# A change to a kernel

A Trainium2 kernel in raw Bass. Each change is traced through the code before it is run; then its result is given, and at the end why.

## The inputs

From the reference program:

~~~python
D_MODEL = 1024
BATCH = 1
SEQ = 512
DEPTH = 1
CHUNK = 64
EPS = 1e-6
A_HEADS = 8
A_HEAD_DIM = 64
A_WIDTH = A_HEADS * A_HEAD_DIM
A_LEFT_CHUNKS = 8
A_MAX_REL = 128
B_HEADS = 8
B_KEY_DIM = 64
B_VAL_DIM = 64
B_KWIDTH = B_HEADS * B_KEY_DIM
B_VWIDTH = B_HEADS * B_VAL_DIM
C_HEADS = 8
C_Q_RANK = 256
C_KV_RANK = 128
C_NOPE = 64
C_ROPE = 32
C_V = 64
C_WIDTH = C_HEADS * C_V
C_QBLOCK = 128
ROPE_BASE = 10000.0
N_BRANCH = 3
BRANCH_WIDTH = 512
D_FF = 4 * D_MODEL
IN_SPLIT_SIZES = (A_WIDTH, A_WIDTH, A_WIDTH,
                  B_KWIDTH, B_KWIDTH, B_VWIDTH, B_VWIDTH,
                  C_Q_RANK, C_KV_RANK, C_ROPE,
                  N_BRANCH * D_MODEL)
IN_COLS = sum(IN_SPLIT_SIZES)
DEPTH_2 = 2
Q_BLOCK = 128
N_MIXERS = 2
SB_HEADS = 16
SB_HEAD_DIM = D_MODEL // SB_HEADS
DIFF_HEADS = 8
DIFF_HEAD_DIM = D_MODEL // (2 * DIFF_HEADS)
DIFF_V_DIM = 2 * DIFF_HEAD_DIM
ROPE_THETA = 500000.0
ROT_DIM = DIFF_HEAD_DIM // 4
D_FF_2 = -(-8 * D_MODEL // (3 * 256)) * 256
def setup_inputs(seed=0):
    out = dict(first_inputs(seed))
    for name, value in second_inputs(seed + 1).items():
        if name != "x":
            out[name + "_2"] = value
    return out
def setup_inputs(seed=0):
    import zlib
    import numpy as np
    out = dict(_drawn_inputs(seed))
    spreads = {}
    factors = {'rel_bias': 3.809,
     'mla_q_norm_g': 8.0,
     'mla_kv_norm_g': 7.627,
     'attn_norm_2': 3.023,
     'q_norm_2': 8.0,
     'k_norm_2': 8.0,
     'lambda_q1_2': 4.648,
     'lambda_k1_2': 3.596,
     'lambda_q2_2': 3.644,
     'lambda_k2_2': 8.0,
     'sub_norm_2': 28.834,
     'ffn_norm_2': 3.21}
    for name, (base, spread) in spreads.items():
        noise = np.random.default_rng([zlib.crc32(name.encode()), seed]).standard_normal(out[name].shape)
        drawn = base * np.exp(spread * noise) if base else spread * noise
        out[name] = __import__('jax').numpy.asarray(drawn.astype(out[name].dtype))
    for name, factor in factors.items():
        out[name] = (out[name] * factor).astype(out[name].dtype)
    return out
~~~

## The kernel

This version passes the check below. Parts that the changes do not touch are left out, as marked.

~~~python
from contextlib import ExitStack
import numpy as np
import concourse.bass as bass
from concourse import mybir
ALU = mybir.AluOpType
ACT = mybir.ActivationFunctionType
F32 = mybir.dt.float32
F32R = mybir.dt.float32r
U32 = mybir.dt.uint32
I32 = mybir.dt.int32
AX = mybir.AxisListType.X
P = 128
T = 512
# ... lines 14 to 85 left out
def interleave(main, side, ratio, ahead=True):
    owed, m, s = 0.0, True, True
    while m or s:
        rest = []
        if m:
            t = next(main, None)
            m = t is not None
            if m:
                products, rest = t
                yield products, []
                if not ahead:
                    yield [], rest
                    rest = []
        owed += ratio
        while s and (owed >= 1 or not m):
            owed -= 1
            t = next(side, None)
            s = t is not None
            if s:
                yield t, rest
                rest = []
        yield [], rest
class Unit:
    def __init__(self, kind, w, k0, nk, c0, ncol, src, ev, **arg):
        self.kind, self.w, self.k0, self.nk, self.c0, self.ncol = kind, w, k0, nk, c0, ncol
        self.src, self.ev, self.arg = src, ev, arg
        self.n = ncol // P if kind == "rows" else 4
        self.chunks, self.banks = [], []
        self.done, self.act, self.dve, self.scaled = ([0] * self.n for _ in range(4))
        self.sig = self.tile = 0
# ... lines 116 to 122 left out
def rows(w, k0, nk, c0, ncol, src, ev, **arg):
    return Unit("rows", w, k0, nk, c0, ncol, src, ev, **arg)
# ... lines 125 to 147 stand in the diff
        self.g, self.P2, self.P1 = g, ((0, 1, 2), (0, 1, 2, 3))[g], ((3, 4), (4, 5))[g]
        self.PT = (("F8",) * 4, ("F8", "F0") * 2)[g]
    def X(self, i):
# ... lines 151 to 153 left out
    def i(self, i):
        return 16 * self.g + i + 1
# ... lines 156 to 167 left out
class Plan:
    def __init__(self):
        self.steps, self.chunks, self.later, self.brought, self.lows = [], [], [], set(), []
        self.banks, self.turn, self.ups = (0, 1, 2, 3), 0, []
        self.make()
        self.count()
    def add(self, *step):
        self.steps.append(step)
# ... lines 176 to 187 left out
    def low(self):
        out, self.lows = self.lows, []
        return out
# ... lines 191 to 220 left out
        if u.ev in ("bq", "bg"):
            self.defer(1, "ev2", u)
        return steps
    def heads(self, u):
# ... lines 225 to 231 left out
    def dense(self, units, more=None):
        n = 0
        for u in units:
            self.place(u)
            if u.kind == "rows":
                pieces = [(0, j * u.nk + k, j * u.nk + k + 2) for j in range(u.n) for k in range(0, u.nk, 2)]
            else:
                pieces = [(i, a, a + 2) for i in range(4) for a in range(0, 8, 2)]
            for piece in pieces:
                tick = self.low() + self.due() + (more or {}).get(n, [])
                n += 1
                if u.kind == "rows" and piece[2] % u.nk == 0:
                    tick += self.ready(u, piece[2] // u.nk - 1)
                if u.kind == "cols" and piece[2] == 8:
                    tick += self.split(u.chunks[piece[0]] + 2)
                    if piece[0] == 3:
                        tick.append(("ev", u))
                        if u.ev == "dq":
                            self.heads(u)
                yield [("mm", u, *piece)], tick
        rest = self.due(True)
        if rest:
            yield [], rest
    def run(self, ticks):
        for t in ticks:
# ... lines 257 to 263 stand in the diff
            yield [("df", d, n)]
            if n >= 8 and n % 4 == 0:
# ... lines 266 to 271 left out
    def hgrn(self):
        for _ in range(7):
# ... lines 274 to 279 left out
        ends = []
# ... lines 281 to 308 left out
        for _ in range(4):
# ... lines 310 to 314 left out
        second, a = steps(1), ATTN["C0"]
# ... lines 316 to 328 left out
    def out(self, w, k0, nk, src, norm=None, **arg):
        ncol = 1024 // nk
        return [rows(w, k0, nk, c0, ncol, src, "out", m=c0 // P, norm=norm, **arg) for c0 in range(0, D, ncol)]
# ... lines 332 to 338 stand in the diff
        uB += [rows(win, 0, 8, 3072 + j * P, P, h0, "bg", j=j, wk=4 + j) for j in range(4)]
        uF = [cols(win, 2560, 512, h0, "vcopy", to="F0"), cols(win, 2048, 512, h0, "bf")]
        uGA = self.gate_up(0, "yA")
        uC = [cols(win, 3584, 416, h0, "c")]
# ... lines 343 to 352 left out
        for idx, ff, e, norm in ((0, ff2a, 4, 4), (1, ff2b, 6, None)):
            for c in range(6):
                up, k0, nj, f = [], max(4 * c - 2, 0), 4 if c else 2, 8 + 6 * idx + c
                self.f_tile.append(tile)
                for j in range(nj):
                    c0, wk = (k0 + j) * P, (k0 + j) % 8
                    gate = rows(("w_gate_2", idx), 0, 8, c0, P, ("h", e), "fgate", wk=wk)
# ... lines 360 to 376 left out
        self.uA, self.uB, self.uF, self.uGA, self.uC, self.uGB, self.uGC, self.uO = uA, uB, uF, uGA, uC, uGB, uGC, uO
# ... lines 378 to 402 left out
                more[5] = [("column", v)]
            return more
# ... lines 405 to 416 stand in the diff
        self.run(self.dense(uF[1:]))
        self.banks = (0, 1)
        recurrence = list(self.hgrn())
        self.run(interleave(self.dense(uGA, {i: [("bf", uF[1], i)] for i in range(4)}), iter(recurrence[:-4]), 49 / 48, False))
# ... lines 421 to 461 left out
    def count(self):
        mm = act = dve = sig = xp = scaled = 0
        self.chunk_done = [0] * len(self.chunks)
        self.x_added = {}
        for step in self.steps:
            if step[0] == "mm":
                _, u, i, a, b = step
# ... lines 469 to 471 left out
                if u.kind == "cols" and i < 3 and b == 8:
                    mm += 1
                    self.chunk_done[u.chunks[i]] = mm
                if u.kind == "cols" and i == 3 and a >= 4:
                    mm += 2
                    u.done[a - 4], u.done[a - 3] = mm - 1, mm
                    self.chunk_done[u.chunks[3]] = mm
# ... lines 479 to 490 stand in the diff
                    elif u.ev in ("vcopy", "c", "dq"):
                        act, dve = act + j % 2, dve + 1 - j % 2
                    elif u.ev == "fgate":
# ... lines 494 to 503 left out
            elif step[0] == "bf":
                _, u, i = step
# ... lines 506 to 512 left out
        self.x_at = {}
        for e, units in (("out", self.uO), ("fin", self.ff1[7][1]), ("S", self.uoS[1]), ("F", self.ff2a[5][1]),
                         ("D", self.uoD[1]), ("E", self.ff2b[5][1])):
            for u in units:
                for j in range(u.n):
                    self.x_at[e, u.arg["m"] + j] = u.dve[j]
# ... lines 519 to 532 stand in the diff
    yb_h yb_l
    c_n c_u c_t c_tc c_rp c_qs c_qa c_qp c_kt c_kta c_ktd c_ks c_ka c_kd c_kp
    sb_z sb_m sb_e sb_l sb_p sb_sp sb_u sb_w sb_ws sb_o sb_yh sb_yl
    dn_tb dn_q dn_s dn_r dn_o dn_p dt_t dt_a""".split()
class Once:
    def __init__(self, e, S):
        self.e, self.S, self.seen = e, S, {}
    def wait_ge(self, name, n):
        if n > self.seen.get(name, 0):
            self.seen[name] = n
            self.e.wait_ge(self.S[name], n)
class Memory:
    def __init__(self, nc, ctx):
        def sb(n, w, dt=F32):
            return ctx.enter_context(nc.sbuf_tensor(n, [P, w], dt))
        self.x = sb("x", 8 * T)
        self.hh, self.hl = sb("hh", 8 * T, F32R), sb("hl", 8 * T, F32R)
        self.raw = [sb(f"raw{i}", 1024) for i in range(2)]
        self.wh, self.wl = [], []
        for i in range(2):
            self.wh.append(sb(f"wh{i}", 1024, F32R))
            self.wl.append(sb(f"wl{i}", 1024, F32R))
        self.R = [sb(f"R{i}", 2048, F32R) for i in range(4)]
        self.F = {f"F{i}": sb(f"F{i}", 2048) for i in range(9)}
        self.W = [sb(f"W{i}", T) for i in range(9)]
        self.st = sb("st", 22 * 8)
        self.misc, self.pos = sb("misc", 204), sb("posn", 8, I32)
        self.C, self.G = sb("C", NCONST), sb("G", NG)
        self.ps = ctx.enter_context(nc.psum_tensor("ps", [P, 8 * T], F32))
        self.bank = [self.ps[:, i * T:(i + 1) * T] for i in range(8)]
    def const(self, n, w=P):
        return self.C[:, CX[n]:CX[n] + w]
    def gain(self, n, i=0, w=1):
        return self.G[:, GX[n] + i:GX[n] + i + w]
    def f4(self, n):
        return self.F[n][:].rearrange("p (a t) -> p a t", a=4)
    def V(self, i):
        return self.F["F7"][:, i * T:(i + 1) * T]
    def stat(self, i):
        return self.st[:, 8 * (i % 16):8 * (i % 16) + 8]
# ... lines 573 to 605 left out
        s, nk = u.chunks[i] % 2, (u.nk if u.kind == "rows" else 2)
        return [b[s][:, 0:nk * u.ncol].rearrange("p (k c) -> p k c", k=nk) for b in (self.wh, self.wl)]
    def tile(self, src, k):
        ks = slice(k * T, (k + 1) * T)
        if src[0] == "merged":
            ks, i = slice((k % 4) * T, (k % 4 + 1) * T), 2 if k < 4 else 0
            return [self.R[i][:, ks], self.R[i + 1][:, ks]]
        return [b[:, ks] for b in self.pair(src)]
    def pair(self, src):
        name, c = src
        if name == "h":
            return self.hh, self.hl
        n = c % 2 if name == "f" else {"yA": 0, "yB": 1, "yC": 0, "yS0": 0, "yS1": 1, "yD0": 0, "yD1": 1}[name]
        return self.R[2 * n], self.R[2 * n + 1]
# ... lines 620 to 646 left out
    def c_value(self):
        return self.F["F6"][:].rearrange("p (t h d) -> p t h d", t=4, h=8)
# ... lines 649 to 679 left out
def tensor_program(pe, S, B, plan):
    at = Once(pe, S)
    emptied = {}
    ident = B.const("ident")
    def empty(bank):
        for name, n in emptied.get(bank, ()):
            at.wait_ge(name, n)
        return B.bank[bank]
    def transposes(bank, ins, rows=P):
        for i, a in enumerate(ins):
            last = pe.transpose(bank[0:rows, i * P:(i + 1) * P], a, ident)
        return last
# ... lines 692 to 732 left out
    def mm(u, i, a, b):
# ... lines 734 to 737 left out
    def stat(v):
        bank, ones = empty(7), B.const("onesD")
        at.wait_ge("con", 16)
        if v == 0:
            for m in range(0, 8, 2):
                at.wait_ge("n_add", m // 2 + 1)
                last = pe.matmul(bank[:], ones, B.W[m][:], start=m == 0, stop=m == 6)
        else:
            at.wait_ge("n_addp", 6 * v)
            pe.matmul(bank[:], ones, B.W[0][:], start=True, stop=False)
            at.wait_ge("n_sq", 8 * v + 8)
            last = pe.matmul(bank[:], ones, B.W[7][:], start=False, stop=True)
        last.then_inc(S["n_st"], 1)
        emptied[7] = (("n_r", 2 * v + 1),)
        if v == 2:
            bank = empty(6)
            at.wait_ge("fin_add", 6)
            pe.matmul(bank[:], ones, B.fin(0), start=True, stop=False)
            at.wait_ge("fin_sq", 8)
            pe.matmul(bank[:], ones, B.fin(7), start=False, stop=True).then_inc(S["fin_st"], 1)
            emptied[6] = (("fin_t", 1),)
    def column(v):
        bank = empty(6)
        at.wait_ge(*root_ready(H_OF_NORM[v]))
        for tt in range(4):
            last = pe.matmul(bank[:, tt:tt + 1], B.W[8][:, tt * P:(tt + 1) * P], ident[:, 0:1], start=True, stop=True)
# ... lines 764 to 818 stand in the diff
        two = [empty(b), empty(b + 1)]
        uq, uk = plan.ud[d.g][0:2]
        at.wait_ge("dt_a", 4 * uk.arg["at"] + h + 1)
        q, k = B.f4(uq.arg["to"])[:, h, qt * P:(qt + 1) * P], B.f4(uk.arg["to"])[:, h, 0:nk]
        for j in range(2):
            rr = slice(64 * j, 64 * j + 64)
# ... lines 825 to 829 left out
        bank = empty(6)
# ... lines 831 to 833 left out
        emptied[6] = (("df_p", d.i(i)),)
    def diff_product(d, h):
        pt, uv = B.f4(d.PT[h]), plan.ud[d.g][2]
        bank = empty(7)
        at.wait_ge("df_p", d.i(4 * h + 3))
        for kt in range(4):
# ... lines 840 to 843 left out
        emptied[7] = (("df_y", d.h(h)),)
# ... lines 845 to 854 left out
        bank = empty(6)
        at.wait_ge("df_sq", d.h(h))
        pe.matmul(bank[:], B.const("ones128"), B.W[7 + h % 2][:], start=True, stop=True).then_inc(S["df_st"], 1)
        emptied[6] = (("df_ln", 2 * d.h(h) - 1),)
    def h_turn(p):
        bank = empty(6)
# ... lines 861 to 863 left out
        emptied[6] = (("hg_tc", p + 1),)
    def h_decay(tt):
        b = 4 + tt % 2
        bank = empty(b)
# ... lines 868 to 870 left out
        emptied[b] = (("hg_de", tt + 1),)
    def h_exp(p, lv):
        bank = empty(6)
        A = B.const(f"A{lv}" if lv < 7 else "AQ")
# ... lines 875 to 877 left out
        emptied[6] = (("hg_xe", h_made(p, lv)),)
# ... lines 879 to 911 left out
        bank = empty(7)
# ... lines 913 to 930 left out
        emptied[7] = (("hg_d", 2 * p + 1),)
    def h_ms(p):
        bank = empty(6)
        at.wait_ge("hg_sq", p + 1)
        pe.matmul(bank[:], B.const("bd64"), B.V(3), start=True, stop=True).then_inc(S["hg_ms"], 1)
        emptied[6] = (("hg_r", 2 * p + 1),)
    def c_turn(j):
        bank = empty((6, 1)[j % 2])
# ... lines 939 to 945 left out
        bank = empty(b)
# ... lines 947 to 953 left out
        emptied[b] = (("c_qa", 4 * g + tt + 1),)
    def c_heads(g, h, n, name):
        b = (6, 1)[h % 2]
        bank = empty(b)
        src = B.F[name]
        transposes(bank, [src[:, tt * 384 + h * 96:tt * 384 + h * 96 + 96] for tt in range(4)], 96).then_inc(S["c_kt"], 1)
        emptied[b] = (("c_kta" if h % 2 else "c_ktd", 4 * g + 2 * n + h // 2 + 1),)
# ... lines 961 to 966 left out
        bank = empty(b)
# ... lines 968 to 970 left out
        emptied[b] = (("c_ka", 4 * g + tt + 1), ("c_kd", 4 * g + tt + 1))
# ... lines 972 to 1020 left out
        bank = empty(6)
        at.wait_ge("dn_o", 4 * n + 4)
        src = B.F[u.arg["raw"]]
        transposes(bank, [src[:, tt * T + h * P:tt * T + (h + 1) * P] for tt in range(4)]).then_inc(S["dt_t"], 1)
        emptied[6] = (("dt_a", 4 * n + h + 1),)
    todo = {"mm": mm, "stat": stat, "column": column, "at": attn, "df": diff, "df_norm": diff_norm,
            "h_turn": h_turn, "h_decay": h_decay, "h_exp": h_exp, "h_state": h_state, "h_score": h_score,
            "h_out": h_out, "h_ms": h_ms, "c_turn": c_turn, "c_q": c_q, "c_qt": c_qt, "c_kv": c_kv, "c_kt": c_kt,
            "sb": sb, "dt": dt}
# ... lines 1030 to 1032 left out
def scalar_program(act, S, B, plan, load_table):
    at = Once(act, S)
# ... lines 1035 to 1038 left out
        _, _, _, r, rc, _ = B.angles()
# ... lines 1040 to 1047 left out
        (_, _, _, nk, _, ncol), s = plan.chunks[n], n % 2
# ... lines 1049 to 1067 left out
    def root(v):
        to = B.fin_root(0) if v == 2 else B.W[8][:]
# ... lines 1070 to 1073 left out
        act.activation(to, to, ACT.Exp, scale=-0.5).then_inc(S["n_r"], 1)
    def root2():
        t = B.fin_root(1)
        at.wait_ge("fin_t", 2)
        act.activation(t, t, ACT.Ln, bias=eps, scale=1.0).then_inc(S["fin_a"], 1)
        at.wait_ge("fin_a", 1)
        act.activation(t, t, ACT.Exp, scale=-0.5).then_inc(S["fin_a"], 1)
    def merge(m):
        if m >= 4:
            at.wait_ge("mm", plan.uGC[-1].end())
        at.wait_ge("x_add", 8 + m + 1)
        act.copy(B.tile(("merged", 1), m)[0], B.xt(m)).then_inc(S["h_hi"], 1)
    def ev(u, *js):
        if u.ev in ("bq", "bg", "gate", "fgate"):
# ... lines 1088 to 1099 stand in the diff
                act.mul(B.F[to][:, j * T:(j + 1) * T], bank[:], B.column(u.src[1])[:, j:j + 1]).then_inc(S["ev_a"], 1)
            elif u.ev == "c" and j % 2:
                at.wait_ge("n_c", 1)
                at.wait_ge("mm", u.done[j])
                act.mul(B.F["F4"][:, j * 416:(j + 1) * 416], bank[:, 0:416], B.column(0)[:, j:j + 1]).then_inc(S["ev_a"], 1)
            elif u.ev == "relu2":
                n = u.arg["tile"]
                at.wait_ge("ev_d", u.dve[j])
                if n >= 4:
                    at.wait_ge("f_hi", n - 3)
                    at.wait_ge("f_lo", n - 3)
                act.activation(B.W[4 + n % 4][:], B.W[n % 4][:], ACT.Square).then_inc(S["ev_a"], 1)
# ... lines 1112 to 1119 left out
    def ev_low(u, j):
        squares(u.arg["norm"], u.arg["m"] + j)
    def high(u, w):
        js = slice(u.arg["j"] * T, (u.arg["j"] + 1) * T)
        act.copy(B.pair(("f", u.arg["f"]))[0][:, js], B.W[w][:]).then_inc(S["f_hi"], 1)
    def sigmoid(u):
        bank = B.bank[u.banks[0]]
# ... lines 1127 to 1134 left out
                    at.wait_ge("f_lo", u.arg["before"].arg["tile"] + 1)
# ... lines 1136 to 1139 left out
        at.wait_ge("sig", u.sig - 1)
        act.activation(w[:], w[:], ACT.Exp, scale=-1.0).then_inc(S["sig"], 1)
    def bf(u, i):
        k = B.f4("F1")
        if i < 2:
            for n in (2 * i, 2 * i + 1):
                at.wait_ge("bf_m", n + 1)
                act.activation(B.W[4 + n][:], B.W[4 + n][:], ACT.Exp, scale=-1.0).then_inc(S["bf_e"], 1)
                at.wait_ge("bf_e", 2 * n + 1)
                act.activation(B.W[4 + n][:], B.W[4 + n][:], ACT.Ln, bias=one).then_inc(S["bf_e"], 1)
        else:
            for n in (2 * i - 4, 2 * i - 3):
# ... lines 1152 to 1182 stand in the diff
            at.wait_ge("df_y", d.h(h))
            act.copy(B.R[2 * d.g][:, h * T:(h + 1) * T], B.W[7 + h % 2][:]).then_inc(S["df_yh"], 1)
# ... lines 1185 to 1193 left out
    def diff_exp(d, i):
        nk, b, st = (i % 4 + 1) * P, d.X(i), B.two_stats(i)
# ... lines 1196 to 1201 left out
    def diff_copy(d, i):
        h, qt = i // 4, i % 4
# ... lines 1204 to 1209 left out
        src = B.bank[6][:, 0:(qt + 1) * P].rearrange("p (k t) -> p k t", k=qt + 1)
# ... lines 1211 to 1239 left out
        act.activation(w, w, ACT.Exp, scale=-0.5).then_inc(S["hg_r"], 1)
# ... lines 1241 to 1262 left out
    def c_heads(g, h, n, name):
        if h % 2:
# ... lines 1265 to 1268 left out
            act.copy(B.F[name][0:96, h * T:(h + 1) * T], B.bank[(6, 1)[h % 2]][0:96, :]).then_inc(S["c_kta"], 1)
    def c_qt(g, h):
        c_heads(g, h, 0, C_HEADS[g][0])
    def c_kv(g, tt):
# ... lines 1273 to 1278 stand in the diff
        c_heads(g, h, 1, C_HEADS[g][1])
    def sb(g, s):
        for hf in range(2):
            if s < 16:
                v, _, kt = sb_item(g, s)
                w, i, n = B.sb_weights(v, hf), 2 * v + hf, T - kt * P
                at.wait_ge("sb_m", i + 1)
                act.activation(w[:, 0:n], w[:, 0:n], ACT.Exp).then_inc(S["sb_e"], 1)
                at.wait_ge("sb_e", 2 * i + 1)
                act.activation(w[:, 0:n], w[:, 0:n], ACT.Ln, bias=one).then_inc(S["sb_e"], 1)
            if hf == 0 and 1 <= s < 17:
                v, _, kt = sb_item(g, s - 1)
# ... lines 1291 to 1308 left out
        act.activation(s, s, ACT.Ln, bias=eps, scale=1.0 / 64).then_inc(S["dn_r"], 1)
        at.wait_ge("dn_r", 2 * n + 1)
        act.activation(s, s, ACT.Exp, scale=-0.5).then_inc(S["dn_r"], 1)
# ... lines 1312 to 1314 left out
        gain = B.gain("kc") if n % 2 else B.misc_part("qcol")
        act.mul(B.F[u.arg["to"]][:, h * T:(h + 1) * T], B.bank[6][:], gain).then_inc(S["dt_a"], 1)
    todo = {"begin": begin, "late": late, "split": split, "first": first, "root": root, "root2": root2, "merge": merge, "at": attn, "df": diff, "df_norm": diff_norm,
# ... lines 1318 to 1323 left out
def vector_program(dve, S, B, plan):
    at = Once(dve, S)
    x_done = {}
    def low(lo, src, hi, name):
        dve.tensor_tensor(lo, src, hi.bitcast(F32), ALU.subtract).then_inc(S[name], 1)
    def late():
        pf, ang, kk, r, rc, ad = B.angles()
# ... lines 1331 to 1336 stand in the diff
        for tt in range(4):
            dve.tensor_scalar(ang[:, tt * 16:(tt + 1) * 16], B.const("invA", 16), pf[:, tt:tt + 1], None, ALU.mult)
# ... lines 1339 to 1344 left out
        dve.tensor_scalar(kk, kk, 12582912.0, None, ALU.add).then_inc(S["su_d"], 1)
        at.wait_ge("su_d", 11)
        dve.tensor_scalar(kk, kk, -12582912.0, None, ALU.add).then_inc(S["su_d"], 1)
# ... lines 1348 to 1382 left out
        (_, _, _, nk, _, ncol), s = plan.chunks[n], n % 2
# ... lines 1384 to 1422 left out
    def scale(u, j, to):
        at.wait_ge(*root_ready(u.src[1]))
        at.wait_ge("mm", u.done[j])
        dve.tensor_tensor(to[:], B.bank[u.banks[j]][:], B.W[8][:], ALU.mult).then_inc(S["ev_s"], 1)
    def ev(u, *js):
        if u.ev == "bf":
# ... lines 1429 to 1440 stand in the diff
                js = slice(u.arg["j"] * T, (u.arg["j"] + 1) * T)
                at.wait_ge(*root_ready(u.src[1]))
                at.wait_ge("mm", u.done[j])
                dve.scalar_tensor_tensor(out=B.F[u.arg["to"]][:, js], in0=bank[:], scalar=0.125, in1=B.W[8][:],
                                         op0=ALU.mult, op1=ALU.mult).then_inc(S["ev_d"], 1)
            elif u.ev in ("vcopy", "dq") and j % 2 == 0:
                to = u.arg["to"] if u.ev == "vcopy" else u.arg["raw"]
                at.wait_ge("n_c", COLUMN_OF[NORM_OF_H[u.src[1]]] + 1)
                at.wait_ge("mm", u.done[j])
                dve.tensor_scalar(B.F[to][:, j * T:(j + 1) * T], bank[:], B.column(u.src[1])[:, j:j + 1], None,
                                  ALU.mult).then_inc(S["ev_d"], 1)
# ... lines 1452 to 1467 left out
                    at.wait_ge("ev_a", plan.tile_unit[n - 4].act[0])
# ... lines 1469 to 1478 left out
                dve.tensor_tensor(w[:], bank[:], w[:], ALU.mult).then_inc(S["ev_d"], 1)
# ... lines 1480 to 1484 left out
                dve.tensor_tensor(w[:], bank[:], w[:], ALU.mult).then_inc(S["ev_d"], 1)
# ... lines 1486 to 1494 left out
        js = slice(u.arg["j"] * T, (u.arg["j"] + 1) * T)
        at.wait_ge("f_hi", u.arg["tile"] + 1)
        low(lo[:, js], w[:], hi[:, js], "f_lo")
    def ev_up(u, j, bank):
        m, gate = u.arg["m"] + j, u.arg["gates"][j]
        w = B.W[gate.arg["at"] % 4]
        to = w[:] if u.arg["n"] else B.xt(m)
        at.wait_ge("sig", gate.sig)
        at.wait_ge("mm", u.done[j])
        dve.tensor_tensor(to, bank[:], w[:], ALU.mult).then_inc(S["ev_d"], 1)
# ... lines 1505 to 1513 left out
        dve.tensor_tensor(B.xt(m), bank[:], before, ALU.add).then_inc(S["ev_d"], 1)
        x_done[m] = ("ev_d", u.dve[j])
    def ev2(u):
        bank, w = B.bank[u.banks[0]], B.W[u.arg["wk"]]
        js = slice(u.arg["j"] * T, (u.arg["j"] + 1) * T)
# ... lines 1519 to 1523 left out
    def bf(u, i):
# ... lines 1525 to 1528 left out
        if i < 2:
            for n in (2 * i, 2 * i + 1):
                at.wait_ge("mm", u.done[n])
                dve.tensor_scalar(B.W[4 + n][:], B.bank[u.banks[n]][:], root[:, n:n + 1], -30.0, ALU.mult,
                                  ALU.max).then_inc(S["bf_m"], 1)
        else:
            at.wait_ge("bf_z", 1)
            for n in (2 * i - 4, 2 * i - 3):
# ... lines 1537 to 1539 left out
                                         op0=ALU.mult, op1=ALU.max).then_inc(S["bf_l"], 1)
                at.wait_ge("bf_l", n + 1)
# ... lines 1542 to 1572 stand in the diff
            bias = B.x[:, h * 256:(h + 1) * 256]
            at.wait_ge("bias", 16)
            if i >= 4:
                at.wait_ge("at_t", a.i(i - 4))
            if nk > 256:
                dve.tensor_scalar(src[:, 0:nk - 256], b[:, 0:nk - 256], B.gain("far", h), None, ALU.add)
            dve.tensor_tensor(src[:, nk - near:nk], b[:, nk - near:nk], bias[:, 256 - near:256],
                              ALU.add).then_inc(S["at_b"], 1)
        else:
            dve.memset(b[0:64, nk - 64:nk], NEG).then_inc(S["at_b"], 1)
# ... lines 1583 to 1593 stand in the diff
        if 2 <= n < 18:
            diff_weights(d, n - 2)
# ... lines 1596 to 1607 left out
        nk, two = (i % 4 + 1) * P, B.two_banks(d.X(i))
# ... lines 1609 to 1612 left out
    def diff_weights(d, i):
        nk, st = (i % 4 + 1) * P, B.two_stats(i)
# ... lines 1615 to 1625 left out
        dve.tensor_copy(B.f4("F2")[:, p, :], B.bank[6][:]).then_inc(S["hg_tc"], 1)
# ... lines 1627 to 1640 left out
        state, _ = B.k_state()
# ... lines 1642 to 1658 left out
        _, Sc = B.k_state()
# ... lines 1660 to 1664 left out
        for hf in range(2):
# ... lines 1666 to 1696 left out
        gain = B.gain("mq", j) if j < 2 else B.gain("mkv")
# ... lines 1698 to 1708 left out
        src = B.bank[(4, 5, 0)[tt % 3]][:].rearrange("p (h d) -> p h d", h=4)
        at.wait_ge("c_ka", 4 * g + tt + 1)
        dve.tensor_copy(B.c_value()[:, tt, 4 * g:4 * g + 4, :], src[:, :, 64:128]).then_inc(S["c_kd"], 1)
    def c_kt(g, h):
        c_heads(g, h, 1, C_HEADS[g][1])
    def sb(g, s):
# ... lines 1715 to 1730 left out
        if 3 <= s:
            v, p, kt = sb_item(g, s - 3)
            if kt == 0:
                ys = slice(p * T, (p + 1) * T)
# ... lines 1735 to 1748 left out
    todo = {"late": late, "late2": late2, "split_low": split_low, "first": first, "root": root, "root2": root2, "xfin": xfin, "column": column,
# ... lines 1750 to 1755 left out
def gpsimd_program(pool, S, B, plan):
    at = Once(pool, S)
    x_done, last, count = {}, ["", 0], {}
    def ran(name):
        count[name] = count.get(name, 0) + 1
        last[:] = name, count[name]
    def alone():
        if last[1]:
            at.wait_ge(*last)
    def begin():
# ... lines 1766 to 1778 stand in the diff
                m = u.arg["m"] + j
                at.wait_ge("ev_d", u.dve[j])
                if m in x_done:
                    at.wait_ge("x_add", x_done[m])
                alone()
                pool.tensor_tensor(B.xt(m), B.xt(m), B.W[u.arg["gates"][j].arg["at"] % 4][:], ALU.add).then_inc(S["x_add"], 1)
                ran("x_add")
                x_done[m] = plan.x_added[u.arg["n"], m]
    def ev_low(u, j):
        if 1 <= u.arg["m"] + j < 7:
            add_squares(u.arg["norm"], u.arg["m"] + j)
    def add_squares(v, m):
        at.wait_ge("n_sq", 8 * v + m + 1)
        alone()
        pool.tensor_tensor(B.W[0][:], B.W[0][:], B.W[m][:], ALU.add).then_inc(S["n_addp"], 1)
        ran("n_addp")
        if v == 2:
            at.wait_ge("fin_sq", m + 1)
            alone()
# ... lines 1798 to 1804 stand in the diff
    def h_weigh(p, lv):
        n = 6 * p + lv - 1
# ... lines 1807 to 1810 left out
        pool.tensor_tensor(B.h_keys(n)[:], B.f4("F2")[:, p, :], B.h_decays(n), ALU.mult).then_inc(S["hg_k"], 1)
# ... lines 1812 to 1832 left out
    def c_rope():
        _, kr, tmp = B.c_parts()
# ... lines 1835 to 1849 left out
               12 * g + 6 * (tt // 2))
    def c_kv(g, tt):
# ... lines 1852 to 1857 stand in the diff
        ran("c_kp")
    def earlier(ap, name):
        alone()
# ... lines 1861 to 1863 left out
    def sb(g, s):
        if 1 <= s < 17 and sb_item(g, s - 1)[2] in (1, 2):
            v, _, kt = sb_item(g, s - 1)
# ... lines 1867 to 1872 left out
        for hf in range(2):
            if s < 16:
                v, _, kt = sb_item(g, s)
                at.wait_ge("sb_l", 2 * v + hf + 1)
                earlier(B.sb_logs(kt, hf)[:, kt * P:(kt + 1) * P], "sb_p")
            if hf == 0 and 1 <= s < 17:
                v, _, kt = sb_item(g, s - 1)
# ... lines 1880 to 1892 left out
    def dn_rope(u):
# ... lines 1894 to 1896 left out
        for tt in range(4):
            at.wait_ge(*plan.freed(u, tt)[0])
# ... lines 1899 to 1905 left out
        pool.tensor_tensor(x1, tmp[0], tmp[1], ALU.subtract).then_inc(S["dn_p"], 1)
        ran("dn_p")
# ... lines 1908 to 1914 stand in the diff
            todo[step[0]](*step[1:])
MLA = [("mla_w_uq", 0, 0, 2, 0, 384), ("mla_w_ukv", 0, 0, 1, 0, 512), ("mla_w_uq", 0, 0, 2, 384, 384),
       ("mla_w_ukv", 0, 0, 1, 512, 512)]
def sync_program(sp, S, B, plan, dram):
    at = Once(sp, S)
    starts, size = [], 0
    for _, _, _, nk, _, ncol in plan.chunks + MLA:
# ... lines 1922 to 1925 left out
    def begin():
# ... lines 1927 to 1931 left out
    def split(n):
        _, _, _, nk, _, ncol = plan.chunks[n]
# ... lines 1934 to 1942 left out
    def late():
# ... lines 1944 to 1946 left out
        sp.dma_start(B.x[:, 0:2048], dram["bias"]).then_inc(S["bias"], 16)
    def latent(g):
        i = len(plan.chunks) + 2 * g
        sp.dma_start(B.F["F8"][:, 0:768], weight(i, 2, 384)).then_inc(S["cw"], 16)
        sp.dma_start(B.F["F8"][:, 768:1280], weight(i + 1, 1, 512)).then_inc(S["cw"], 16)
# ... lines 1952 to 1955 left out
    def c_kt(g, h):
        if g == 0 and h == 3:
            at.wait_ge("c_qs", 4)
# ... lines 1959 to 1965 stand in the diff
        ms = slice((u.arg["m"] + j) * T, (u.arg["m"] + j + 1) * T)
        at.wait_ge("ev_d", u.dve[j])
        sp.dma_start(dram["out"][:, ms], B.x[:, ms]).then_inc(S["out"], 16)
    todo = {"begin": begin, "split": split, "late": late, "c_turn": c_turn, "c_kt": c_kt, "again": again, "ship": ship}
# ... lines 1970 to 1973 left out
def emit(nc, ctx, plan, dram):
    S = {n: ctx.enter_context(nc.semaphore(n)) for n in SEMS}
    B = Memory(nc, ctx)
# ... lines 1977 to 1981 left out
    def _(e):
        tensor_program(e, S, B, plan)
    @block.vector
    def _(e):
        vector_program(e, S, B, plan)
    @block.scalar
    def _(e):
        scalar_program(e, S, B, plan, load_table)
    @block.gpsimd
    def _(e):
        gpsimd_program(e, S, B, plan)
    @block.sync
    def _(e):
# ... lines 1995 to 1997 left out
    for name, idx, k0, nk, c0, ncol in keys:
# ... lines 1999 to 2013 left out
    plan = Plan()
# ... lines 2015 to 2029 left out
~~~

## The check

Each version is built for the chip and then run in the instruction-level simulator with its race detector on. The run must end, and the outputs must be finite and agree with the reference within bounds. A version can fail by a data race, a semaphore race, a deadlock, NaN or inf, wrong values, a read of memory that it has not written, or a refusal by the build. The simulator fills memory that was never written with NaN and refuses most reads of bytes that still belong to an earlier tile. The race detector takes semaphore waits and drains, with what follows from them, as order. Queue order serves between TensorE's matmuls and transposes, except in the row-tile case below; on another engine it does not order a compute instruction's write after an earlier compute instruction's read, whatever the distance. It also counts as data races, when nothing orders them, two engines on one PSUM bank and 32-partition quadrant, reads included; two matmuls from different row tiles of one tiling mode into one bank and quadrant; and two Pool instructions in which different Q7 cores both read or both write the same 16 partitions, the cores being counted from each operand's start partition. A wait on an engine's compute instruction covers its earlier compute instructions. Most reads of SBUF or PSUM bytes last written under another tensor's name are refused, padding included.

## Change 1, to the kernel above

~~~diff
--- before.py
+++ after.py
@@ -125,23 +125,24 @@
 def cols(w, c0, ncol, src, ev, **arg):
     return Unit("cols", w, 0, 8, c0, ncol, src, ev, **arg)
 class Attn:
-    def __init__(self, name, heads, item0, P1, y0=0):
-        self.name, self.heads, self.nt, self.y0 = name, heads, 4 * heads, y0
-        self.item0, self.head0, self.tile0 = item0, item0 // 4, item0 // 8
-        self.X, self.TB, self.P1, self.PT = (4, 5, 0), (6, 1), P1, "F7"
-        self.e, self.w, self.t, self.o = 1, 2, 4, 5
+    def __init__(self, name, heads, item0, X, TB, P1, PT):
+        self.name, self.nt, self.item0 = name, 4 * heads, item0
+        self.X, self.TB, self.P1, self.PT = X, TB, P1, PT
+        self.e, self.w, self.t, self.o = 1, 2, 3, 4
     def i(self, i):
         return self.item0 + i + 1
-    def turned(self, i):
-        return ("at_pa" if i % 2 == 0 else "at_pd"), (self.item0 + i) // 2 + 1
-    def head(self, h):
-        return self.head0 + h + 1
-    def tile(self, y):
-        return self.tile0 + y + 1
+    def pair(self, p):
+        return self.item0 // 8 + p + 1
+    def where(self, i):
+        return i // 8, i % 8 // 2, i % 2
+    def to(self, i):
+        return self.PT[i // 8 % len(self.PT)][i % 2]
+    def ends(self, n):
+        return n // 8 if n % 8 == 7 and 0 <= n < self.nt else None
 ATTN = {
-    "A": Attn("A", 8, 0, (0, 1, 2, 3)),
-    "C0": Attn("C0", 4, 32, (4, 5, 6, 7)),
-    "C1": Attn("C1", 4, 48, (4, 5, 6, 7), 2),
+    "A": Attn("A", 8, 0, (4, 5, 0, 1), (6,), (0, 1, 2, 3), (("F7", "F5"), ("F8", "F1"))),
+    "C0": Attn("C0", 4, 32, (4, 5, 0), (6, 1), (4, 5, 6, 7), (("F7", "F2"),)),
+    "C1": Attn("C1", 4, 48, (4, 5, 0), (6, 1), (4, 5, 6, 7), (("F7", "F2"),)),
 }
 class Diff:
     def __init__(self, g):
@@ -257,7 +258,7 @@
             for part in t:
                 self.steps.extend(part)
     def attn(self, a):
-        for n in range(a.nt + a.o + 1):
+        for n in range(a.nt + a.o + 2):
             yield [("at", a, n)]
     def diff(self, d):
         for n in range(23):
@@ -332,7 +333,7 @@
     def make(self):
         win, win2a, win2b = ("w_in", 0), ("w_in_2", 0), ("w_in_2", 1)
         h0, h1 = ("h", 0), ("merged", 1)
-        uA = [rows(win, 0, 8, j * P, P, h0, "qsplit", to=("F0", "F1"), j=j) for j in range(4)]
+        uA = [rows(win, 0, 8, j * P, P, h0, "qcopy", to="F0", j=j) for j in range(4)]
         uA += [rows(win, 0, 8, 512 + j * P, P, h0, "kcopy", to="F2", j=j) for j in range(4)]
         uA += [cols(win, 1024, 512, h0, "vcopy", to="F3")]
         uB = [rows(win, 0, 8, 1536 + j * P, P, h0, "bq", j=j, wk=4 + j) for j in range(4)]
@@ -405,12 +406,11 @@
         self.add("begin")
         self.steps += self.split(0) + self.low() + [("first", m) for m in range(6)]
         self.steps += self.split(1) + self.low() + [("first", m) for m in (6, 7)]
-        self.add("zero", "F0", "F1")
         self.run(self.dense(uA[:8], roots(0, True) | {6: [("late",)], 9: [("late2",)]}))
         self.banks = (0, 1, 6, 7)
         self.run(self.dense(uA[8:]))
         self.banks = (2, 3)
-        self.run(interleave(self.dense(uB), self.attn(ATTN["A"]), 37 / 32))
+        self.run(interleave(self.dense(uB), self.attn(ATTN["A"]), 38 / 32))
         self.banks = (0, 1, 2, 3)
         self.run(self.dense(uF[:1]))
         self.banks = (4, 5, 6, 7)
@@ -479,12 +479,12 @@
             elif step[0] == "ev":
                 u = step[1]
                 for j in step[2:] or range(u.n):
-                    if u.ev in ("qsplit", "bq", "bg", "gate", "fgate", "fup"):
+                    if u.ev in ("bq", "bg", "gate", "fgate", "fup"):
                         scaled += 1
                         u.scaled[j] = scaled
                     if u.ev == "relu2":
                         act, dve = act + 1, dve + 1
-                    elif u.ev in ("qsplit", "bq", "bg", "gate"):
+                    elif u.ev in ("bq", "bg", "gate"):
                         act += 1
                     elif u.ev == "bf":
                         pass
@@ -519,14 +519,14 @@
     def freed(self, u, j):
         if u.ev == "gate":
             return (("ev_s", u.scaled[j]),)
-        if u.ev == "qsplit" or (u.ev in ("vcopy", "c", "dq") and j % 2):
+        if u.ev in ("vcopy", "c", "dq") and j % 2:
             return (("ev_a", u.act[j]),)
         return (("ev_d", u.dve[j]),)
 SEMS = """pos gain con con2 x0 x1 x2 x3 bias xr0 xr1 xr2 xr3 cw out raw0 raw1
-    w_hi w_lo mm ev_a ev_d ev_s sig f_hi f_lo x_add zero
+    w_hi w_lo mm ev_a ev_d ev_s sig f_hi f_lo x_add
     su_d su_a su_p n_sq n_add n_addp n_st n_r n_ct n_c h_hi h_lo
     fin_sq fin_add fin_st fin_t fin_a fin_x
-    at_s at_b at_m at_e at_r at_w at_t at_pa at_pd at_o at_yh at_yl
+    at_s at_b at_m at_e at_r at_w at_t at_p at_o at_yh at_yl
     df_s df_b df_m df_e df_r df_c df_w df_t df_p df_o df_sq df_st df_ln df_y df_yh df_yl
     bf_z bf_m bf_e bf_l bf_k
     hg_t hg_tc hg_ds hg_de hg_dk hg_z hg_xs hg_xe hg_k hg_q hg_s hg_c hg_u hg_st hg_tq hg_o hg_sq hg_ms hg_r hg_d
@@ -764,55 +764,56 @@
         last.then_inc(S["n_ct"], 1)
         emptied[6] = (("n_c", COLUMN_OF[v] + 1),)
     def attn_scores(a, i):
-        h, qt = i // 4, i % 4
+        p, qt, hf = a.where(i)
         nk, qs = (qt + 1) * P, slice(qt * P, (qt + 1) * P)
+        b = a.X[i % len(a.X)]
+        bank = empty(b)
         if a.name == "A":
-            at.wait_ge("zero", 2)
-            for name, n in plan.freed(plan.uA[h // 2], 0) + plan.freed(plan.uA[4 + h // 2], 0):
+            for name, n in plan.freed(plan.uA[p], 0) + plan.freed(plan.uA[4 + p], 0):
                 at.wait_ge(name, n)
-            q, k = B.f4(f"F{h % 2}")[:, h // 2, :], B.f4("F2")[:, h // 2, :]
+            rr = slice(64 * hf, 64 * hf + 64)
+            q, k = B.f4("F0")[rr, p, :], B.f4("F2")[rr, p, :]
         else:
-            g = int(a.name[1])
+            g, h = int(a.name[1]), 2 * p + hf
             at.wait_ge("c_kta" if h % 2 else "c_ktd", 4 * g + 3 + h // 2)
             q, k = (B.F[f][0:96, h * T:(h + 1) * T] for f in C_HEADS[g])
-        b = a.X[i % 3]
-        bank = empty(b)
         pe.matmul(bank[:, 0:nk], q[:, qs], k[:, 0:nk], start=True, stop=True).then_inc(S["at_s"], 1)
         emptied[b] = (("at_b" if a.name == "A" else "at_e", a.i(i)),)
     def attn_turn(a, i):
-        qt = i % 4
-        b = a.TB[i % 2]
+        b = a.TB[i % len(a.TB)]
         bank = empty(b)
-        p = B.W[a.P1[i % 4]]
+        w = B.W[a.P1[i % 4]]
         at.wait_ge("at_w", a.i(i))
-        transposes(bank, [p[:, kt * P:(kt + 1) * P] for kt in range(qt + 1)]).then_inc(S["at_t"], 1)
-        emptied[b] = (a.turned(i),)
-    def attn_product(a, h):
-        pt = B.f4(a.PT)
-        y = h // 2
-        if h % 2 == 0:
-            empty(7)
-        r0 = 64 * (h % 2)
-        at.wait_ge(*a.turned(4 * h + 2))
-        at.wait_ge(*a.turned(4 * h + 3))
+        transposes(bank, [w[:, kt * P:(kt + 1) * P] for kt in range(a.where(i)[1] + 1)]).then_inc(S["at_t"], 1)
+        emptied[b] = (("at_p", a.i(i)),)
+    def attn_product(a, p):
+        bank = empty(7)
+        at.wait_ge("at_p", a.i(8 * p + 7))
         for kt in range(4):
-            if a.name == "A":
-                v = B.f4("F3")[:, kt, h * 64:(h + 1) * 64]
-                at.wait_ge(*plan.freed(plan.uA[8], kt)[0])
-            else:
-                g = int(a.name[1])
-                v = B.c_value()[:, kt, 4 * g + h, :]
-                at.wait_ge("c_kd", 4 * g + 4)
-            last = pe.matmul(B.bank[7][r0:r0 + 64, kt * P:T], v, pt[:, kt, kt * P:T], start=kt == 0, stop=kt == 3)
+            for hf in range(2):
+                if a.name == "A":
+                    v = B.f4("F3")[:, kt, p * P + 64 * hf:p * P + 64 * hf + 64]
+                    at.wait_ge(*plan.freed(plan.uA[8], kt)[0])
+                else:
+                    g = int(a.name[1])
+                    v = B.c_value()[:, kt, 4 * g + 2 * p + hf, :]
+                    at.wait_ge("c_kd", 4 * g + 4)
+                last = pe.matmul(bank[64 * hf:64 * hf + 64, kt * P:T], v, B.f4(a.to(8 * p + hf))[:, kt, kt * P:T],
+                                 start=kt == 0, stop=kt == 3, skip_group_check=True)
         last.then_inc(S["at_o"], 1)
-        emptied[7] = (("at_yh", a.tile(y)), ("at_yl", a.tile(y)))
+        emptied[7] = (("at_yh", a.pair(p)), ("at_yl", a.pair(p)))
     def attn(a, n):
         if n < a.nt:
-            attn_scores(a, n)
-        if (n - a.o) % 4 == 3 and 0 <= n - a.o < a.nt:
-            attn_product(a, (n - a.o) // 4)
+            if a.name != "A":
+                attn_scores(a, n)
+            elif n % 2 == 0:
+                attn_scores(a, n)
+                attn_scores(a, n + 1)
         if 0 <= n - a.t < a.nt:
             attn_turn(a, n - a.t)
+        p = a.ends(n - a.o)
+        if p is not None:
+            attn_product(a, p)
     def diff_scores(d, i):
         h, qt = i // 4, i % 4
         nk, b = (qt + 1) * P, d.X(i)
@@ -1088,12 +1089,7 @@
             return sigmoid(u)
         for j in js or range(u.n):
             bank = B.bank[u.banks[j]]
-            if u.ev == "qsplit":
-                js = slice(u.arg["j"] * T, (u.arg["j"] + 1) * T)
-                at.wait_ge("ev_s", u.scaled[j])
-                act.copy(B.F[u.arg["to"][0]][0:64, js], bank[0:64, :])
-                act.copy(B.F[u.arg["to"][1]][64:128, js], bank[64:128, :]).then_inc(S["ev_a"], 1)
-            elif u.ev in ("vcopy", "dq") and j % 2:
+            if u.ev in ("vcopy", "dq") and j % 2:
                 to = u.arg["to"] if u.ev == "vcopy" else u.arg["raw"]
                 at.wait_ge("n_c", COLUMN_OF[NORM_OF_H[u.src[1]]] + 1)
                 at.wait_ge("mm", u.done[j])
@@ -1152,31 +1148,30 @@
                 at.wait_ge("ev_d", u.dve[n])
                 act.activation(k[:, n, :], k[:, n, :], ACT.Exp, scale=-1.0).then_inc(S["bf_k"], 1)
     def attn(a, n):
-        if (n - a.o) % 8 == 7 and 0 <= n - a.o < a.nt:
-            h = (n - a.o) // 4
-            y = a.y0 + h // 2
-            at.wait_ge("at_o", a.head(h))
-            act.copy(B.R[0][:, y * T:(y + 1) * T], B.bank[7][:]).then_inc(S["at_yh"], 1)
-        i = n - a.t
-        if 0 <= i < a.nt and i % 2 == 0:
-            turned(a, i)
         i = n - a.e
         if 0 <= i < a.nt:
-            nk, p, st = (i % 4 + 1) * P, B.W[a.P1[i % 4]], B.stat(i)
-            src = p if a.name == "A" else B.bank[a.X[i % 3]]
+            nk, w, st = (a.where(i)[1] + 1) * P, B.W[a.P1[i % 4]], B.stat(i)
+            src = w if a.name == "A" else B.bank[a.X[i % len(a.X)]]
             if i >= 4:
                 at.wait_ge("at_t", a.i(i - 4))
             at.wait_ge("at_m", a.i(i))
-            act.activation(p[:, 0:nk], src[:, 0:nk], ACT.Exp, bias=st[:, 0:1],
+            act.activation(w[:, 0:nk], src[:, 0:nk], ACT.Exp, bias=st[:, 0:1],
                            accum_out=st[:, 1:2]).then_inc(S["at_e"], 1)
+        if 0 <= n - a.t < a.nt:
+            turned(a, n - a.t)
+        p = a.ends(n - a.o - 1)
+        if p is not None:
+            y = a.pair(p) - 1
+            ys = slice(y % 4 * T, (y % 4 + 1) * T)
+            at.wait_ge("at_o", y + 1)
+            act.copy(B.R[0][:, ys], B.bank[7][:]).then_inc(S["at_yh"], 1)
     def turned(a, i):
-        h, qt = i // 4, i % 4
-        if h:
-            at.wait_ge("at_o", a.head(h - 1))
+        p, qt, _ = a.where(i)
+        at.wait_ge("at_o", a.pair(p) - len(a.PT))
         at.wait_ge("at_t", a.i(i))
-        dst = B.f4(a.PT)[:, 0:qt + 1, qt * P:(qt + 1) * P]
-        src = B.bank[a.TB[i % 2]][:, 0:(qt + 1) * P].rearrange("p (k t) -> p k t", k=qt + 1)
-        act.copy(dst, src).then_inc(S["at_pa"], 1)
+        dst = B.f4(a.to(i))[:, 0:qt + 1, qt * P:(qt + 1) * P]
+        src = B.bank[a.TB[i % len(a.TB)]][:, 0:(qt + 1) * P].rearrange("p (k t) -> p k t", k=qt + 1)
+        act.copy(dst, src).then_inc(S["at_p"], 1)
     def diff(d, n):
         if n >= 10 and n % 4 == 2:
             h = n // 4 - 2
@@ -1273,6 +1268,7 @@
         at.wait_ge("c_ks", 4 * g + tt + 1)
         if g:
             at.wait_ge("c_kt", 8 * g)
+            at.wait_ge("at_o", ATTN["C0"].pair(1))
         src = B.bank[(4, 5, 0)[tt % 3]][:].rearrange("p (h d) -> p h d", h=4)
         act.copy(B.c_heads("F2", tt)[:, :, 0:64], src[:, :, 0:64]).then_inc(S["c_ka"], 1)
     def c_kt(g, h):
@@ -1331,6 +1327,7 @@
         at.wait_ge("con", 16)
         at.wait_ge("gain", 16)
         at.wait_ge("pos", 16)
+        at.wait_ge("su_p", 1)
         at.wait_ge("n_st", 1)
         dve.tensor_copy(pf, B.pos[:]).then_inc(S["su_d"], 1)
         at.wait_ge("su_d", 1)
@@ -1429,12 +1426,13 @@
             return
         for j in js or range(u.n):
             bank = B.bank[u.banks[j]]
-            if u.ev in ("qsplit", "bq", "bg"):
+            if u.ev in ("bq", "bg"):
                 scale(u, j, bank)
             elif u.ev == "qcopy":
                 js = slice(u.arg["j"] * T, (u.arg["j"] + 1) * T)
                 at.wait_ge(*root_ready(u.src[1]))
-                at.wait_ge("ev_d", plan.x_at["out", 7])
+                if u.src == ("h", 3):
+                    at.wait_ge("ev_d", plan.x_at["out", 7])
                 at.wait_ge("mm", u.done[j])
                 dve.tensor_tensor(B.F[u.arg["to"]][:, js], bank[:], B.W[8][:], ALU.mult).then_inc(S["ev_d"], 1)
             elif u.ev == "kcopy":
@@ -1542,31 +1540,22 @@
                 dve.scalar_tensor_tensor(out=k[:, n, :], in0=bank[:], scalar=root[:, n:n + 1], in1=nlf[:, n, :],
                                          op0=ALU.mult, op1=ALU.add).then_inc(S["ev_d"], 1)
     def attn(a, n):
-        if (n - a.o - 1) % 8 == 7 and 0 <= n - a.o - 1 < a.nt:
-            h = (n - a.o - 1) // 4
-            ys = slice((a.y0 + h // 2) * T, (a.y0 + h // 2 + 1) * T)
-            at.wait_ge("at_yh", a.tile(h // 2))
-            low(B.R[1][:, ys], B.bank[7][:], B.R[0][:, ys], "at_yl")
-        i = n - a.t
-        if 0 <= i < a.nt and i % 2:
-            turned(a, i)
         i = n - a.e
         if 0 <= i < a.nt:
             masked(a, i)
         i = n - a.w
         if 0 <= i < a.nt:
             weights(a, i)
-    def turned(a, i):
-        h, qt = i // 4, i % 4
-        if h:
-            at.wait_ge("at_o", a.head(h - 1))
-        at.wait_ge("at_t", a.i(i))
-        dst = B.f4(a.PT)[:, 0:qt + 1, qt * P:(qt + 1) * P]
-        src = B.bank[a.TB[i % 2]][:, 0:(qt + 1) * P].rearrange("p (k t) -> p k t", k=qt + 1)
-        dve.tensor_copy(dst, src).then_inc(S["at_pd"], 1)
+        p = a.ends(n - a.o - 2)
+        if p is not None:
+            y = a.pair(p) - 1
+            ys = slice(y % 4 * T, (y % 4 + 1) * T)
+            at.wait_ge("at_yh", y + 1)
+            low(B.R[1][:, ys], B.bank[7][:], B.R[0][:, ys], "at_yl")
     def masked(a, i):
-        h, nk = i // 4, (i % 4 + 1) * P
-        src = b = B.bank[a.X[i % 3]]
+        p, qt, hf = a.where(i)
+        h, nk = 2 * p + hf, (qt + 1) * P
+        src = b = B.bank[a.X[i % len(a.X)]]
         at.wait_ge("at_s", a.i(i))
         if a.name == "A":
             src, near = B.W[a.P1[i % 4]], min(nk, 256)
@@ -1583,11 +1572,11 @@
         at.wait_ge("at_b", a.i(i))
         dve.tensor_reduce(B.stat(i)[:, 0:1], src[:, 0:nk], AX, ALU.max, negate=True).then_inc(S["at_m"], 1)
     def weights(a, i):
-        nk, p, st = (i % 4 + 1) * P, B.W[a.P1[i % 4]], B.stat(i)
+        nk, w, st = (a.where(i)[1] + 1) * P, B.W[a.P1[i % 4]], B.stat(i)
         at.wait_ge("at_e", a.i(i))
         dve.reciprocal(st[:, 2:3], st[:, 1:2]).then_inc(S["at_r"], 1)
         at.wait_ge("at_r", a.i(i))
-        dve.tensor_scalar(p[:, 0:nk], p[:, 0:nk], st[:, 2:3], None, ALU.mult).then_inc(S["at_w"], 1)
+        dve.tensor_scalar(w[:, 0:nk], w[:, 0:nk], st[:, 2:3], None, ALU.mult).then_inc(S["at_w"], 1)
     def diff(d, n):
         if 1 <= n < 17:
             diff_masked(d, n - 1)
@@ -1766,13 +1755,6 @@
         at.wait_ge("gain", 16)
         pool.tensor_copy(B.stat(0)[:, 2:3], B.G[:, 0:1]).then_inc(S["su_p"], 1)
         ran("su_p")
-    def zero(even, odd):
-        alone()
-        pool.memset(B.F[even][64:128, :], 0.0).then_inc(S["zero"], 1)
-        ran("zero")
-        alone()
-        pool.memset(B.F[odd][0:64, :], 0.0).then_inc(S["zero"], 1)
-        ran("zero")
     def ev(u, *js):
         for j in js or range(u.n):
             if u.ev == "up" and u.arg["n"]:
@@ -1798,7 +1780,7 @@
             pool.tensor_tensor(B.fin(0), B.fin(0), B.fin(m), ALU.add).then_inc(S["fin_add"], 1)
             ran("fin_add")
     def h_zero():
-        at.wait_ge("at_o", ATTN["A"].head(7))
+        at.wait_ge("at_o", ATTN["A"].pair(3))
         alone()
         pool.memset(B.F["F3"][:, 1024:2048], 0.0).then_inc(S["hg_z"], 1)
         ran("hg_z")
@@ -1852,6 +1834,8 @@
         _, kr, _ = B.c_parts()
         at.wait_ge("c_rp", 6)
         at.wait_ge("c_kt", 8 * g)
+        if g:
+            at.wait_ge("at_o", ATTN["C0"].pair(1))
         alone()
         pool.tensor_copy(B.c_heads("F2", tt)[:, :, 64:96],
                          kr[:, tt, :].unsqueeze(1).to_broadcast([P, 4, 32])).then_inc(S["c_kp"], 1)
@@ -1908,7 +1892,7 @@
         alone()
         pool.tensor_tensor(x2, tmp[2], tmp[3], ALU.add).then_inc(S["dn_p"], 1)
         ran("dn_p")
-    todo = {"begin": begin, "zero": zero, "ev": ev, "ev_low": ev_low, "h_zero": h_zero, "h_weigh": h_weigh, "c_rope": c_rope,
+    todo = {"begin": begin, "ev": ev, "ev_low": ev_low, "h_zero": h_zero, "h_weigh": h_weigh, "c_rope": c_rope,
             "c_q": c_q, "c_kv": c_kv, "sb": sb, "dn_tables": dn_tables, "dn_rope": dn_rope}
     for step in plan.steps:
         if step[0] in todo:
@@ -1959,7 +1943,7 @@
             at.wait_ge("c_ks", 4)
             latent(1)
     def again(i):
-        at.wait_ge("at_o", ATTN["C1"].head(3))
+        at.wait_ge("at_o", ATTN["C1"].pair(1))
         sp.dma_start(B.F[f"F{i // 2}"][:, 1024 * (i % 2):1024 * (i % 2 + 1)],
                      dram["x"][:, i * 1024:(i + 1) * 1024]).then_inc(S[f"xr{i}"], 16)
     def ship(u, j):
~~~

### Trace

**Step 1, hunks.**
- `Attn`: new X, TB, P1, PT tuples, lags e,w,t,o = 1,2,3,4, and `pair`, `where`, `to`, `ends`. C drops `y0`.
- `Plan.attn`: nt+o+2 steps. `uA[:4]`: `qcopy` to F0. The `zero` step goes, the ratio becomes 38/32, and `count` and `freed` lose `qsplit`.
- SEMS: `zero`, `at_pa`, `at_pd` out, `at_p` in.
- PE: scores on 64 partitions for A, banks 4,5,0,1; turns in bank 6 (A) or 6,1 (C); one product per pair in bank 7.
- ACT: `qsplit` out, every turned copy in, yh later in the step, and an `at_o` wait in `c_kv`.
- DVE: `su_p` wait in `late`, a conditional wait in `qcopy`, no turned copies, yl last.
- Pool: `zero` out, `h_zero` rewritten, `c_kv` waits `at_o`. SP: `again` rewritten.

**Step 2, item numbering.** `where(i)` gives p=i//8, qt=i%8//2, hf=i%2. Item 0 is head 0, qt 0; item 1 is head 1, qt 0; item 13 is p=1, qt=2, head 3; item 31 is head 7, qt 3. `pair(p)` is 1..4 for A, 5,6 for C0 and 7,8 for C1. `at_o` rises once per product, so the counts are 4, 6, 8. `at_p` rises once per item: 32, 48, 64, equal to `i(i)`. Destination columns are `y%4`: C0 gives 0,1 and C1 gives 2,3, the same places that `y0` gave. The last yl is at n-6=nt-1, so n=nt+5, inside range(nt+6).

**Step 3, the query data.** Was the zeroing needed? It was, for a contraction over 128 partitions of a head pair. Now `q, k = B.f4("F0")[rr, p, :], B.f4("F2")[rr, p, :]` with rr 0:64 or 64:128 contracts one head. `qcopy` computes `bank * B.W[8]`, as `scale` did, and both operands start on the same legal row tile. The wait on `plan.freed(plan.uA[p], 0)` resolves to `("ev_d", u.dve[j])`. The counting branch for `qcopy` lies in omitted lines, but the kind already has an `ev_d` increment in the vector program.

**Step 4, row tiles in PSUM.** Could both row tiles meet in one bank? Even items use X[0] or X[2], banks 4 and 0, and odd items use 5 and 1. Item 4 returns to bank 4 with hf=0. A bank therefore sees one row tile throughout the phase. `uB` has `self.banks = (2, 3)`, turns have 6 and products 7. The overlap is disjoint by bank.

**Step 5, bank reuse for A.** At n=0 PE issues items 0,1; at n=2 items 2,3; at n=4 items 4,5. Item 5 needs `at_b` of item 1, which DVE supplies at step 2. At n=30 item 31 needs item 27, supplied at step 28. The increment sits on the second read of the score bank, with the first read before it on DVE, so the wait covers both.

**Step 6, progress through the pipeline.** PE at step n turns n-3, needing `at_w` from DVE step n-1. Bank 6 needs `at_p` of item n-4 from ACT step n-1. ACT at step n exponentiates n-1, needing `at_t` of n-5 from PE step n-2, then copies n-3. DVE weights n-2 uses the exponent from ACT step n-1. Product 0 comes at n=11 and needs `at_p` 8, from ACT step 10. The yh copy is at 12 and yl at 13; product 1 at 19 waits for both. For C, ACT at n=11 copies item 8 and waits for `pair(1)-1`, the product PE issues at n=11. That product needs only items 0..7. No cycle appears.

**Step 7, the product.** Each hf writes `bank[64*hf : 64*hf+64]`, distinct quadrants. The Trainium skill's PSUM page says `first_mm` clears bits only over the written quadrants, so hf=1's start does not disturb hf=0's open sum. With kt=0 all 512 columns start; kt=3 adds to 384..511. PT block kt was written for qt>=kt, exactly columns `kt*P:T`. Both heads are covered by `at_p` of item 8p+7, since all copies are now on ACT.

**Step 8, PT buffers in A.** Pair 0 uses F7,F5; pair 1 uses F8,F1; pair 2 returns to the first set and waits `at_o` 1. Do F5, F8 or F1 hold live data? F1 is no longer a query buffer. The `ev2` destinations for `bq` and `bg` are in omitted lines, so no collision is shown. The next F1 writers are `bf` on ACT and DVE: ACT has waited `at_o` 4, and DVE has waited `at_yh` 4, which follows it. The F8 DMA in `latent(0)` has its guard omitted. The printed lines show no missing order.

**Step 9, C and F2.** F2 holds key heads before transposition and now also PT. Group 1's ACT `c_kv` and Pool `c_kv` rewrite F2; both now have `at_o` at `ATTN["C0"].pair(1)`=6, the last read of F2 by C0. The DVE part writes only `c_value`. Group 0's transposes precede ACT's overwrite if their steps stand before attention; ACT's `at_t` wait then covers them. Could the new wait hang? It would if `c_kv(1)` stood before C0's final turned copies on ACT. The order stands in omitted lines 310 to 328, so it cannot be settled; the printed lines show no such placement. The C0 generator keeps its length of 22 steps.

**Step 10, waits lost with removed code.** `zero` had also ordered Pool's `stat(0)[:, 2:3]` before DVE's reciprocal at item 0, through `at_s`. The added `at.wait_ge("su_p", 1)` in `late` restores it, and Pool's `begin` depends only on inputs such as `gain`, so it cannot block. DVE's old `at_o` waits are replaced through `at_yh`. In `qcopy`, `x_at["out", 7]` would be a deadlock for uA; the `("h", 3)` test excludes it, as uA's source is ("h", 0). That the later user has source 3 is in omitted lines; the numbering with feed-forward at 4 and 6 is consistent with it.

**Step 11, remaining neighbours.** W[i%4] is rewritten after `at_t` of i-4 in both `masked` and the exponent. Stats rotate by 16, far beyond a lag of two. `h_zero` waits `pair(3)`=4, the last use of F3 values. `again` waits 8, the last C1 product. No space is added. Every operand keeps a legal memory: ACT reads PSUM and writes SBUF, and Pool touches no PSUM.

**Step 12, weighing.** No printed line yields a fault. The riskiest new access is PT in F2 beside group 1's key writes, closed by the `at_o` waits in both `c_kv` functions. The remaining doubt is the unseen placement of those steps (a hang) and unseen users of F5 and F8 (a race). The forecast is a pass.

Verdict before the run: it passes the check (chance of passing: 70 in 100).

### Result

The version passed the check. It also gave the right result on a Trainium2 chip.

## Why change 1 passed

A near version failed with a data race:

~~~text
RaceCondition: Single-core race (core 0)
WRITE(st) without proper synchronization with prior op WRITE(st) which is Pool instruction #5, but this WRITE is only synchronized with Pool instructions through #4.
Prior Instruction I-19039 :  PL TensorCopy wait:S[gain]>=16 out=[dt.float32@st_set+2:[[176, 128], [1, 1]]] in=[dt.float32@G_set:[[359, 128], [1, 1]]]  update:S[su_p]++1
Current Instruction I-11879 : DVE Reciprocal wait:S[at_e]>=1 out=[dt.float32@st_set+2:[[176, 128], [1, 1]]] in=[dt.float32@st_set+1:[[176, 128], [1, 1]]]  update:S[at_r]++1
~~~

From that version to this one:

~~~diff
--- before.py
+++ after.py
@@ -1328,4 +1328,5 @@
         at.wait_ge("gain", 16)
         at.wait_ge("pos", 16)
+        at.wait_ge("su_p", 1)
         at.wait_ge("n_st", 1)
         dve.tensor_copy(pf, B.pos[:]).then_inc(S["su_d"], 1)
~~~

The easiest place to break was one per-partition word, `stat(0)[:, 2:3]`. Pool's `begin` writes it with `pool.tensor_copy(B.stat(0)[:, 2:3], B.G[:, 0:1])`, which increments `su_p`. For item 0, DVE's `weights` writes it again with `dve.reciprocal(st[:, 2:3], st[:, 1:2])`.

The old kernel ordered them indirectly. TensorE waited `at.wait_ge("zero", 2)` before the first scores, Pool's memsets came after its copy, and DVE waited `at_s`. Splitting each head pair over partitions 0:64 and 64:128 made the memsets needless, and their removal took that path away.

The near version's message names this pair: `PL TensorCopy` with `S[su_p]++1` and `DVE Reciprocal` at `st_set+2`. DVE was synchronized with Pool only through #4, and the copy is #5. The only differing line is `at.wait_ge("su_p", 1)` in DVE's `late`, which runs during the first dense phase, before attention. The deciding rule comes from the check's text and the message: a write needs semaphore order against another engine's earlier write.

The added `at_o` waits guard the reuse of F2 between the C groups. No run shows what happens without them (not run).

The trace in hindsight. Step 10 decided it: it named the order lost with `zero` and the `su_p` wait that restores it, and the near version confirms both. Step 12 ranked F2 as riskiest instead; no run shows a version without those waits.

Step 5 is false in "The increment sits on the second read of the score bank". That holds only for nk of 384 or 512; at 128 or 256 the `tensor_scalar` is skipped and `tensor_tensor` is the only bank read. The closure stands.

Left-out lines carried step 3 (`qcopy` counting), step 8 (users of F5 and F8), step 9 (placement of `c_kv`) and step 10 (the later `qcopy` source). The pass settles these doubts about a hang or race for this build in the simulator; the chip run shows only a right result.

To carry over. When a change deletes an initialisation together with its semaphore, list the earlier instructions of that engine which the wait also covered, and find a remaining wait for each before the next engine touches the same bytes.
